# A change to a kernel

A Trainium2 kernel in Tile. Each change is traced through the code before it is run; then its result is given, and at the end why.

## The inputs

From the reference program:

~~~python
D_MODEL = 1024
BATCH = 1
SEQ = 256
DEPTH = 2
MLA_HEADS = 4
MLA_NOPE = 128
MLA_ROPE = 64
MLA_V = 128
MLA_Q_RANK = 384
MLA_KV_RANK = 256
ROPE_THETA = 10000.0
DIFF_HEADS = 4
DIFF_QK = 64
DIFF_V = 2 * DIFF_QK
MIX_WIDTH = MLA_HEADS * MLA_V + DIFF_HEADS * DIFF_V
IN_SIZES = (MLA_Q_RANK, MLA_KV_RANK, MLA_ROPE,
            DIFF_HEADS * 2 * DIFF_QK, DIFF_HEADS * 2 * DIFF_QK, DIFF_HEADS * DIFF_V)
IN_COLS = MLA_Q_RANK + MLA_KV_RANK + MLA_ROPE + 3 * DIFF_HEADS * 2 * DIFF_QK
NUM_BUCKETS = 32
MAX_DISTANCE = 128
D_FF_DENSE = 2816
N_EXPERTS = 8
TOP_K = 2
D_FF_EXPERT = 3584
N_DENSE = (DEPTH + 1) // 2
N_MOE = DEPTH // 2
DN_ALPHA = (2 * DEPTH) ** 0.25
DN_BETA = (8 * DEPTH) ** -0.25
BLOCK_Q = 128
PLE_DIM = 256
N_EVEN = (DEPTH + 1) // 2
N_ODD = DEPTH // 2
RG_WIDTH = 512
RG_BLOCKS = 8
RG_BLOCK = RG_WIDTH // RG_BLOCKS
RG_CONV = 4
RG_C = 8.0
ML_HEADS = 4
ML_HEAD_DIM = 128
ML_WIDTH = ML_HEADS * ML_HEAD_DIM
ML_CONV = 4
ML_CHUNK = 64
AT_HEADS = 16
def setup_inputs(seed=0):
    out = dict(first_inputs(seed))
    for name, value in second_inputs(seed + 1).items():
        if name != "x":
            out[name + "_2"] = value
    return out
def setup_inputs(seed=0):
    import zlib
    import numpy as np
    out = dict(_drawn_inputs(seed))
    spreads = {}
    factors = {'mla_q_norm': 8.0,
     'mla_kv_norm': 8.0,
     'diff_lambda': 2.745,
     'diff_norm': 6.262,
     'norm_ple_2': 5.795,
     'rg_b_a_2': 8.0,
     'rg_b_x_2': 8.0,
     'ml_conv_b_2': 7.6,
     'at_q_norm_2': 8.0,
     'at_k_norm_2': 8.0,
     'at_sinks_2': 52.279,
     'ff_conv_b_2': 4.494}
    for name, (base, spread) in spreads.items():
        noise = np.random.default_rng([zlib.crc32(name.encode()), seed]).standard_normal(out[name].shape)
        drawn = base * np.exp(spread * noise) if base else spread * noise
        out[name] = __import__('jax').numpy.asarray(drawn.astype(out[name].dtype))
    for name, factor in factors.items():
        out[name] = (out[name] * factor).astype(out[name].dtype)
    return out
~~~

## The kernel

This version passes the check below. Parts that the changes do not touch are left out, as marked.

~~~python
import heapq
import math
from contextlib import ExitStack
import concourse.bass as bass
import concourse.tile as tile
from concourse import mybir
from concourse._compat import with_exitstack
F32 = mybir.dt.float32
F32R = mybir.dt.float32r
I32 = mybir.dt.int32
AF = mybir.ActivationFunctionType
ALU = mybir.AluOpType
AX = mybir.AxisListType
ADD, SUB, MUL, MAX = ALU.add, ALU.subtract, ALU.mult, ALU.max
P = 128
D = 1024
KD = D // P
S = 256
NT = S // P
DN_ALPHA = 4.0 ** 0.25
LAMBDA_INIT = [0.8 - 0.6 * math.exp(-0.3 * l) for l in range(2)]
C_COLS = 704
CW = 352
FF_DENSE = 2816
FF_EXP = 3584
N_EXP = 8
NEG = -1e30
MAGIC = 0x5F3759DF
RAW_BUFS, W_BUFS, S_BUFS, X_BUFS, ROW_BUFS, SM_BUFS = 5, 4, 40, 8, 2, 20
EXP_FLOATS = 3 * D * FF_EXP
CST = {}
def _cst_layout():
    at = 0
    for name, n in (("ident", 128), ("mask", 256), ("band", 256), ("uincl", 128), ("ustrict", 128),
                    ("sstrict", 128), ("ones", 128), ("iota", 256), ("ropetm", 128), ("tri", 128),
                    ("invf", 32)):
        CST[name] = (at, at + n)
        at += n
    return at
CST_COLS = _cst_layout()
PP = {}
def _pp_layout():
    at = 0
    for name, n in (("dnorm", 2), ("hy_b", 16), ("rg_w", 16), ("rg_b", 4), ("rg_ba", 4), ("rg_bx", 4),
                    ("rg_lam", 4), ("ml_w", 32), ("ml_b", 8), ("ml_n", 4), ("ff_w", 144), ("ff_b", 48)):
        PP[name] = (at, at + n)
        at += n
    return at
PP_COLS = _pp_layout()
ROWS = ["ln1_g0", "ln1_b0", "ln2_g0", "ln2_b0", "ln1_g1", "ln1_b1", "ln2_g1", "ln2_b1",
        "mix0", "ffn0", "ple0", "mix1", "ffn1", "ple1", "c0", "c1", "hyvo", "misc"]
class Ops:
    def __init__(self, nc, tc, sb, psum, wpack, rows):
        self.nc, self.tc, self.sb, self.psum = nc, tc, sb, psum
        self.wpack, self.rows = wpack, rows
        self.at = 0
        self.ahead, self.parts, self.ready = [], [], []
        self.clock, self.seq, self.pending = 0, 0, []
    def later(self, n, fn, *args):
        self.seq += 1
        heapq.heappush(self.pending, (self.clock + n, self.seq, fn, args))
    def tick(self):
        self.clock += 1
        while self.pending and self.pending[0][0] <= self.clock:
            _, _, fn, args = heapq.heappop(self.pending)
            fn(*args)
    def drain(self):
        while self.pending:
            self.clock = max(self.clock, self.pending[0][0])
            _, _, fn, args = heapq.heappop(self.pending)
            fn(*args)
    def prefetch(self, n, F):
        self.ahead = [self.raw(F) for _ in range(n)]
    def raw(self, F):
        if self.ahead:
            t = self.ahead.pop(0)
            assert t.shape[-1] == F
            return t
        t = self.sb.tile([P, 2048], F32, tag="raw", name="raw", bufs=RAW_BUFS)
        self.nc.sync.dma_start(t[:, :F], self.wpack[self.at:self.at + P * F].rearrange("(p f) -> p f", p=P))
        self.at += P * F
        return t[:, :F]
    def split(self, src, hi, lo):
        self.nc.scalar.copy(hi, src)
        self.nc.vector.tensor_tensor(lo, src, hi.bitcast(F32), op=SUB)
    def wsplit(self, src):
        n = src.shape[-1]
        hi = self.sb.tile([P, 1024], F32R, tag="wh", name="wh", bufs=W_BUFS)
        lo = self.sb.tile([P, 1024], F32R, tag="wl", name="wl", bufs=W_BUFS)
        self.split(src, hi[:, :n], lo[:, :n])
        return hi[:, :n], lo[:, :n]
    def _split_next(self, F, n):
        if not self.parts:
            raw = self.raw(F)
            self.parts = [raw[:, c:min(F, c + n)] for c in range(0, F, n)]
        return self.wsplit(self.parts.pop(0))
    def half(self, F, n=1024):
        return self.ready.pop(0) if self.ready else self._split_next(F, n)
    def presplit(self, count, F, n=1024):
        for _ in range(count):
            self.ready.append(self._split_next(F, n))
    def mm3(self, out, lh, ll, rh, rl, start, stop):
        self.nc.tensor.matmul(out, ll, rh, start=start, stop=False)
        self.nc.tensor.matmul(out, lh, rl, start=False, stop=False)
        self.nc.tensor.matmul(out, lh, rh, start=False, stop=stop)
    def ps(self, name="ps"):
        return self.psum.tile([P, 512], F32, tag="ps", name=name, bufs=8)
    def slot(self, dt=F32, name="s"):
        return self.sb.tile([P, 512], dt, tag="s", name=name, bufs=S_BUFS)
    def xtile(self, dt=F32, name="x"):
        return self.sb.tile([P, D], dt, tag="x", name=name, bufs=X_BUFS)
    def row(self, name, n=D):
        t = self.sb.tile([P, D], F32, tag="row", name="row_" + name, bufs=ROW_BUFS)
        i = ROWS.index(name)
        src = self.rows[i:i + 1, :n]
        self.nc.gpsimd.dma_start(t[:, :n], bass.AP(tensor=src.tensor, offset=src.offset, ap=[[0, P], [1, n]]))
        return t[:, :n]
    def small(self, n, name="sm", dt=F32):
        return self.sb.tile([P, 32], dt, tag="sm", name=name, bufs=SM_BUFS)[:, :n]
    def rsqrt(self, v, m, eps, scale=1.0, final=1.0):
        nc = self.nc
        c = (256.0 / 3.0) / final
        w = self.small(m, "rs_w")
        nc.vector.tensor_scalar(w, v, -scale * c * c, -eps * c * c, op0=MUL, op1=ADD)
        y = self.small(m, "rs_y")
        nc.vector.tensor_scalar(y.bitcast(I32), w.bitcast(I32), -0.5, float(MAGIC - 2 ** 30), op0=MUL, op1=ADD)
        z = self.small(m, "rs_z")
        def residual():
            if m == 1:
                nc.vector.scalar_tensor_tensor(z, y, w, y, op0=MUL, op1=MUL)
            else:
                nc.vector.tensor_tensor(z, y, y, op=MUL)
                nc.vector.tensor_tensor(z, z, w, op=MUL)
        residual()
        nc.vector.scalar_tensor_tensor(y, z, 3.0, y, op0=ADD, op1=MUL)
        residual()
        nc.vector.scalar_tensor_tensor(z, z, 40.0 / 3.0, z, op0=ADD, op1=MUL)
        nc.vector.scalar_tensor_tensor(y, z, 80.0, y, op0=ADD, op1=MUL)
        return y
    def new_xT(self, name):
        return XT([self.slot(F32R, f"{name}{i}").rearrange("p (k s) -> p k s", k=2) for i in range(8)])
    def to_xT(self, y, t, X, ident):
        nc = self.nc
        c = slice(t * P, (t + 1) * P)
        for g in range(2):
            pt = self.ps("ptr")
            for k in range(4):
                nc.tensor.transpose(pt[:, k * P:(k + 1) * P], y[:, (4 * g + k) * P:(4 * g + k + 1) * P], ident)
            for h in range(2):
                p3 = pt[:, h * S:(h + 1) * S].rearrange("p (k q) -> p k q", k=2)
                self.split(p3, X.hi[2 * g + h][:, :, c], X.lo[2 * g + h][:, :, c])
    def gemm(self, lhs, parts, nt, head=0, mid=None, skew=0):
        seq = []
        for banks, ks, first, last, w, done in parts:
            kh = 1024 // w
            for i in range(0, len(ks), 2 * kh):
                grp = ks[i:i + 2 * kh]
                for j in range(0, len(grp), kh):
                    kk = grp[j:j + kh]
                    seq.append((banks, kk, w, len(grp) * w, kh * w, first, last, done if kk[-1] == ks[-1] else None))
        held = []
        N = len(seq)
        def emit(items, ts):
            for t in ts:
                for (banks, kk, w, _, _, first, last, _), hi, lo in items:
                    for j, k in enumerate(kk):
                        lh, ll = lhs(k, t)
                        self.mm3(banks[t][:, :w], lh, ll, hi[:, j * w:(j + 1) * w], lo[:, j * w:(j + 1) * w],
                                 k == first, k == last)
# ... lines 170 to 187 left out
    def banks(self, nt=NT):
        return [self.ps("pg") for _ in range(nt)]
    def gemm_cm(self, hi, lo, K, X, out):
        for k in range(K):
            self.mm3(out, hi[:, k * P:(k + 1) * P], lo[:, k * P:(k + 1) * P], X.Hk(k), X.Lk(k), k == 0, k == K - 1)
class XT:
    def __init__(self, tiles):
        self.hi, self.lo = tiles[:4], tiles[4:]
    def Hk(self, k):
        return self.hi[k // 2][:, k % 2, :]
    def Lk(self, k):
        return self.lo[k // 2][:, k % 2, :]
    def __call__(self, k, t):
        c = slice(t * P, (t + 1) * P)
        return self.Hk(k)[:, c], self.Lk(k)[:, c]
class Pairs(XT):
    def __init__(self, hi, lo):
        self.hi, self.lo = ([s.rearrange("p (k s) -> p k s", k=2) for s in v] for v in (hi, lo))
@with_exitstack
def net_kernel(ctx, tc, a, out, taps=None, upto=99):
    nc = tc.nc
    v, act, pe = nc.vector, nc.scalar, nc.tensor
    sb = ctx.enter_context(tc.tile_pool(name="sb", bufs=1))
    psum = ctx.enter_context(tc.tile_pool(name="psum", bufs=1, space=bass.MemoryType.PSUM))
    dram = ctx.enter_context(tc.tile_pool(name="dram", bufs=1, space=bass.MemoryType.DRAM))
    o = Ops(nc, tc, sb, psum, a["wpack"], a["rows"])
    ALLK = list(range(KD))
# ... lines 215 to 219 left out
    def tap(name, ap):
        if taps and name in taps:
            nc.gpsimd.dma_start(taps[name], ap)
    X0 = o.new_xT("x0T")
    for g in range(2):
        xin = sb.tile([P, 4, S], F32, tag="raw", name="xin", bufs=RAW_BUFS)
# ... lines 226 to 228 left out
    cst = sb.tile([P, CST_COLS], F32, tag="cst", name="cst")
    act.dma_start(cst, a["cst"])
    pp = sb.tile([P, PP_COLS], F32, tag="pp", name="pp")
    act.dma_start(pp, a["pp"])
    C = {k: cst[:, u:w] for k, (u, w) in CST.items()}
    Q = {k: pp[:, u:w] for k, (u, w) in PP.items()}
    ident = C["ident"]
    x0 = [o.xtile(name=f"x_{t}") for t in range(NT)]
    bias = sb.tile([P, 4, S], F32, tag="bias", name="bias")
    def bias_rows():
        for t in range(NT):
            nc.gpsimd.dma_start(x0[t], a["x"][tsl(t), :])
        oneh = o.slot(name="oneh")
        nc.gpsimd.dma_start(oneh[:33, :384], a["oneh"])
        relb = o.small(4, "relb")
        v.memset(relb[32:33, :], NEG)
        nc.gpsimd.dma_start(relb[:32, :], a["relb"])
        pb = o.ps("pbias")
        pe.matmul(pb[:4, :384], relb[:33, :], oneh[:33, :384], start=True, stop=True)
        brow = o.slot(name="brow")
        v.tensor_copy(brow[:4, :384], pb[:4, :384])
        bdram = dram.tile([4, 384], F32, tag="bd", name="bdram")
        nc.gpsimd.dma_start(bdram, brow[:4, :384])
        flip = o.slot(name="flip")
        nc.gpsimd.dma_start(flip[:, :P], a["flip"])
        bf = [o.slot(name="bf") for _ in range(2)]
        for g in range(2):
            nc.gpsimd.dma_start(pair(bf[g]), bass.AP(tensor=bdram.tensor, offset=bdram.offset + 768 * g,
                                                     ap=[[1, P], [384, 2], [1, S]]))
        def finish():
            for g in range(2):
                pb = o.ps("pbias")
                pe.matmul(pb, flip[:, :P], bf[g], start=True, stop=True)
                v.tensor_copy(bias[:, 2 * g:2 * g + 2, :], pair(pb))
        o.later(8, finish)
    class LayerNorm:
        def __init__(self, x, gname, bname):
            self.x, self.out, self.st = x, [None] * NT, [None] * NT
            self.G, self.B = o.row(gname), o.row(bname)
        def acc(self, t, n, bank):
            if self.out[t] is None:
                self.out[t], self.st[t] = o.xtile(name="r"), o.small(12, "bn")
            r = self.out[t][:, nsl(n)]
            v.scalar_tensor_tensor(r, self.x[t][:, nsl(n)], DN_ALPHA, bank, op0=MUL, op1=ADD)
            self.stat(t, n)
        def stat(self, t, n):
            v.bn_stats(self.st[t][:, n * 6:(n + 1) * 6], self.out[t][:, nsl(n)])
        def fin(self, t):
            r = self.out[t]
            mv = o.small(2, "mv")
            v.bn_aggr(mv, self.st[t])
            rstd = o.rsqrt(mv[:, 1:2], 1, 1e-5)
            for n in range(2):
                c = nsl(n)
                v.scalar_tensor_tensor(r[:, c], r[:, c], mv[:, 0:1], self.G[:, c], op0=SUB, op1=MUL)
                v.scalar_tensor_tensor(r[:, c], r[:, c], rstd, self.B[:, c], op0=MUL, op1=ADD)
            return r
    class RmsNorm:
        def __init__(self, x, gname, comb=None):
            self.x, self.out, self.ss, self.y = x, [None] * NT, [None] * NT, [None] * NT
            self.G = o.row(gname)
            self.comb = comb or (lambda dst, t, n, bank: v.tensor_tensor(dst, x[t][:, nsl(n)], bank, op=ADD))
        def acc(self, t, n, bank):
            if self.out[t] is None:
                self.out[t] = o.xtile(name="xn")
            self.comb(self.out[t][:, nsl(n)], t, n, bank)
            self.stat(t, n)
        def stat(self, t, n):
            if self.ss[t] is None:
                self.ss[t], self.y[t] = o.small(3, "rss"), o.xtile(name="rmy")
            act.activation(self.y[t][:, nsl(n)], self.out[t][:, nsl(n)], AF.Square, scale=1.0 / 32,
                           accum_out=self.ss[t][:, n:n + 1])
        def fin(self, t):
            y, ss = self.y[t], self.ss[t]
            v.tensor_tensor(ss[:, 2:3], ss[:, 0:1], ss[:, 1:2], op=ADD)
            rstd = o.rsqrt(ss[:, 2:3], 1, 1e-6)
            for n in range(2):
                c = nsl(n)
                v.scalar_tensor_tensor(y[:, c], self.out[t][:, c], rstd, self.G[:, c], op0=MUL, op1=MUL)
            return y
    def boundary(norm, accs, nxt):
        X = o.new_xT("nT")
        accs(0)
        y0 = norm.fin(0)
        if nxt:
            o.presplit(2, *nxt)
        o.to_xT(y0, 0, X, ident)
        accs(1)
        y1 = norm.fin(1)
        return X, lambda: o.to_xT(y1, 1, X, ident)
    def proj(lhs, K, norm, nxt, mid=None):
        b = [o.banks(), o.banks()]
        ks = list(range(K))
        def first():
            for t in range(NT):
                o.later(2, norm.acc, t, 0, b[0][t])
        o.gemm(lhs, [(b[0], ks, 0, K - 1, 512, first), (b[1], ks, 0, K - 1, 512, None)], NT,
               head=4 if mid else 0, mid=mid, skew=4)
        o.drain()
        return boundary(norm, lambda t: norm.acc(t, 1, b[1][t]), nxt)
    def proj_late(lhs, early, late, norm, nxt):
        b = [o.banks(), o.banks()]
        o.gemm(lhs, [(b[0], early, early[0], -1, 512, None), (b[1], early, early[0], -1, 512, None)], NT)
        o.drain()
        o.gemm(lhs, [(b[0], late, -1, late[-1], 512, None), (b[1], late, -1, late[-1], 512, None)], NT, skew=4)
        def accs(t):
            for n in range(2):
                norm.acc(t, n, b[n][t])
        return boundary(norm, accs, nxt)
    def softmax_exp(e, mx, den, bias_col):
        act.activation(e, e, AF.Exp, bias=bias_col, accum_out=den)
    def mixer1(l, X, mid):
        mg = o.new_xT("mgT")
        Gc = o.row(f"c{l}", 640)
        lamr = o.row("misc")
        ls = o.small(8, "lam")
        dng = o.small(1, "dng")
        def lam_chain():
            lt = o.slot(name="lamt")
            for j in range(2):
                u = l * S + 2 * j * 64
                v.tensor_tensor(lt[:, j * 64:(j + 1) * 64], lamr[:, u:u + 64], lamr[:, u + 64:u + 128], op=MUL)
                v.tensor_reduce(ls[:, j:j + 1], lt[:, j * 64:(j + 1) * 64], axis=AX.X, op=ADD)
            act.activation(ls[:, 2:4], ls[:, 0:2], AF.Exp)
            v.tensor_tensor(ls[:, 4:5], ls[:, 3:4], ls[:, 2:3], op=SUB)
            v.tensor_scalar(ls[:, 5:6], ls[:, 4:5], LAMBDA_INIT[l], None, op0=SUB)
            v.tensor_scalar(dng, Q["dnorm"][:, l:l + 1], 1.0 - LAMBDA_INIT[l], None, op0=MUL)
        neglam = ls[:, 5:6]
        cs = [o.xtile(name=f"c{t}") for t in range(NT)]
        ss = o.small(4, "css")
        for n in range(2):
            bc = o.banks()
            o.gemm(X, [(bc, ALLK, 0, KD - 1, CW, None)], NT, head=4 if n == 0 and mid else 0, mid=mid)
            def copy_c(n=n, bc=bc):
                for t in range(NT):
                    if n == 0:
                        act.copy(cs[t][:, :CW], bc[t][:, :CW])
                    else:
                        v.tensor_copy(cs[t][:, CW:C_COLS], bc[t][:, :CW])
            o.later(2, copy_c)
# ... lines 369 to 371 left out
        CQ, CKV = Pairs(*cq), Pairs(*ckv)
# ... lines 373 to 397 left out
        def c_transpose(t):
            c, cols = cs[t], tsl(t)
            pa, pb = o.ps("pca"), o.ps("pcb")
            for k in range(3):
                pe.transpose(pa[:, k * P:(k + 1) * P], c[:, k * P:(k + 1) * P], ident)
            pe.transpose(pa[:, 384:512], krs[t][:, 0:128], ident)
            for k in range(2):
                pe.transpose(pb[:, k * P:(k + 1) * P], c[:, 384 + k * P:384 + (k + 1) * P], ident)
            def evac():
                o.split(pair(pa[:, :S]), CQ.hi[0][:, :, cols], CQ.lo[0][:, :, cols])
                o.split(pa[:, S:384], CQ.hi[1][:, 0, cols], CQ.lo[1][:, 0, cols])
                o.split(pair(pb[:, :S]), CKV.hi[0][:, :, cols], CKV.lo[0][:, :, cols])
                v.tensor_copy(krz[0:64, 0, cols], pa[0:64, 384:512])
                v.tensor_copy(krz[64:128, 1, cols], pa[64:128, 384:512])
# ... lines 412 to 418 left out
        def put_dqk(ch, pc):
            if ch < 4:
                act.copy(dq[ch // 2][:, hsl(ch % 2)], pc)
            else:
                z = pair(kz[ch - 4])
                act.copy(z[0:64, 0, :], pc[0:64, :])
                v.tensor_copy(z[64:128, 1, :], pc[64:128, :])
# ... lines 426 to 434 left out
        def diff_logits(h, t):
            L = P * (t + 1)
            pl = o.ps("pdl")
            pl3 = pair(pl[:, :2 * L])
            z = pair(kz[h])
            pe.matmul(pl3, dq[h // 2][:, (h % 2) * S + t * P:(h % 2) * S + (t + 1) * P], z[:, :, :L], start=True, stop=True)
            e = pair(o.slot(name="de")[:, :2 * L])
            mx = o.small(8, "dmx")
# ... lines 443 to 449 left out
        def diff_mix(h, t, e, mx):
            v.reciprocal(mx[:, 6:8], mx[:, 4:6])
            v.tensor_tensor(mx[:, 7:8], mx[:, 7:8], neglam, op=MUL)
            v.tensor_scalar(e[:, 1, :], e[:, 1, :], mx[:, 7:8], None, op0=MUL)
            v.scalar_tensor_tensor(e[:, 0, :], e[:, 0, :], mx[:, 6:7], e[:, 1, :], op0=MUL, op1=ADD)
            o.later(1, diff_transpose, h, t, e)
        def diff_transpose(h, t, e):
            L = P * (t + 1)
            pt = o.ps("pdt")
            for b in range(t + 1):
                pe.transpose(pt[:, tsl(b)], e[:, 0, tsl(b)], ident)
            aT = o.slot(name="daT")[:, :L]
            act.copy(aT, pt[:, :L])
            o.later(1, diff_pv, h, t, aT)
        def diff_pv(h, t, aT):
            if pos[t] is None:
                pos[t] = o.ps("pdo")
            for b in range(t + 1):
                pe.matmul(pos[t][:, tsl(h)], aT[:, tsl(b)], dv[b][:, tsl(h)], start=b == 0, stop=b == t)
            done[t] += 1
            if done[t] == 4:
                o.later(1, diff_norm, t)
        def diff_norm(t):
            po = pos[t]
            sq = o.slot(name="dsq")
            s4 = o.small(4, "ds4")
            for h in range(4):
                act.activation(sq[:, tsl(h)], po[:, tsl(h)], AF.Square, scale=P ** -0.5, accum_out=s4[:, h:h + 1])
            r4 = o.rsqrt(s4, 4, 1e-5)
            v.tensor_tensor(heads(sq, 4), heads(po, 4), r4[:, :, None].to_broadcast([P, 4, P]), op=MUL)
            o.later(1, diff_outT, t, sq)
        def diff_outT(t, sq):
            pt = o.ps("pdT")
            for h in range(4):
                pe.transpose(pt[:, tsl(h)], sq[:, tsl(h)], ident)
            for g in range(2):
                p3 = pair(pt[:, hsl(g)])
                hi, lo = mg.hi[2 + g][:, :, tsl(t)], mg.lo[2 + g][:, :, tsl(t)]
                act.activation(hi, p3, AF.Copy, scale=dng)
                v.scalar_tensor_tensor(lo, p3, dng, hi.bitcast(F32), op0=MUL, op1=SUB)
# ... lines 490 to 496 left out
        def put_dv():
            for t in range(NT):
                act.copy(dv[t], bv[t])
# ... lines 500 to 507 left out
        def put_qr():
            tq = o.slot(name="tq")
            b2 = [P, 2, S]
            v.tensor_tensor(pair(qr), pair(pqr[0]), cosT[:, 0:1, :].to_broadcast(b2), op=MUL)
            v.tensor_tensor(pair(tq), pair(pqr[1]), cosT[:, 1:2, :].to_broadcast(b2), op=MUL)
            v.tensor_tensor(qr, qr, tq, op=ADD)
        for g in range(4):
# ... lines 515 to 519 left out
            if g < 2:
                pqr.append(pq)
                if g == 1:
                    o.later(1, put_qr)
            else:
                o.later(1, lambda g=g, pq=pq: act.copy(qn[g - 2], pq))
            o.tick()
# ... lines 527 to 540 left out
        def put_vm():
            for t in range(NT):
                act.copy(vm[t], bv2[t])
# ... lines 544 to 548 left out
        def mla_logits(h, t, pT):
            L = P * (t + 1)
            u = (h % 2) * S
            pl = o.ps("pml")[:, :L]
            pe.matmul(pl, qn[h // 2][:, u + t * P:u + (t + 1) * P], kn[h // 2][:, u:u + L], start=True, stop=False)
            pe.matmul(pl, qr[:, (h // 2) * S + t * P:(h // 2) * S + (t + 1) * P], krz[:, h % 2, :L], start=False, stop=True)
            e = o.slot(name="me")[:, :L]
            mx = o.small(4, "mmx")
# ... lines 557 to 561 left out
        def mla_norm(h, t, e, mx, pT):
            v.reciprocal(mx[:, 3:4], mx[:, 2:3])
            v.tensor_scalar(e, e, mx[:, 3:4], None, op0=MUL)
            o.later(0.5, mla_transpose, h, t, e, pT)
        def mla_transpose(h, t, e, pT):
            L = P * (t + 1)
            pt = o.ps("pmt")
            for b in range(t + 1):
                pe.transpose(pt[:, tsl(b)], e[:, tsl(b)], ident)
            act.copy(pT[:, 0:128] if t == 0 else pT[:, 128:384], pt[:, :L])
            o.later(0.5, mla_pv, h, t, pT)
        def mla_pv(h, t, pT):
            g, j = divmod(h, 2)
            if pmo[g] is None:
                pmo[g] = o.ps("pmo")
            for b in range(t + 1):
                src = pT[:, 0:128] if t == 0 else pT[:, 128 + b * P:128 + (b + 1) * P]
                pe.matmul(pmo[g][:, j * S + t * P:j * S + (t + 1) * P], vm[b][:, tsl(h)], src, start=b == 0, stop=b == t)
            mdone[g] += 1
            if mdone[g] == 4:
                o.later(0.5, lambda: o.split(pair(pmo[g]), mg.hi[g], mg.lo[g]))
# ... lines 583 to 591 left out
    def ffn_up(lhs, F, nt, mid=None):
        hT = {}
        def unit(ci, w, pg, pu):
            sg = [None] * nt
            pt = [None] * nt
            def silu():
                for t in range(nt):
                    sg[t] = o.slot(name="sg")
                    act.activation(sg[t][:, :w], pg[t][:, :w], AF.Silu)
            def mul():
                for t in range(nt):
                    v.tensor_tensor(sg[t][:, :w], sg[t][:, :w], pu[t][:, :w], op=MUL)
            def transpose():
                for t in range(nt):
                    pt[t] = o.ps("pht")
                    for b in range(w // P):
                        pe.transpose(pt[t][:, tsl(b)], sg[t][:, tsl(b)], ident)
            def evac():
                for t in range(nt):
                    hi, lo = o.slot(F32R, "hh"), o.slot(F32R, "hl")
                    o.split(pt[t][:, :w], hi[:, :w], lo[:, :w])
                    hT[ci, t] = hi, lo
            return silu, mul, transpose, evac
        for ci, c0 in enumerate(range(0, F, 512)):
# ... lines 616 to 618 left out
            first = ci == 0 and mid
            o.gemm(lhs, [(pg, ALLK, 0, KD - 1, w, None)], nt, head=4 if first else 0, mid=mid if first else None)
            o.later(2, silu)
            o.gemm(lhs, [(pu, ALLK, 0, KD - 1, w, None)], nt)
# ... lines 623 to 625 left out
        def get(k, t):
            hi, lo = hT[k // 4, t]
            return hi[:, tsl(k % 4)], lo[:, tsl(k % 4)]
        return get
    def moe(x, X):
# ... lines 631 to 668 left out
        pp_ = o.ps("ppos")
        nc.tensor.matmul(pp_[:, 0:8], C["ustrict"], sel[:, 0:8], start=True, stop=True)
        nc.tensor.matmul(pp_[:, 8:16], C["ones"], sel[:, 0:8], start=True, stop=False)
        nc.tensor.matmul(pp_[:, 8:16], C["ustrict"], sel[:, 8:16], start=False, stop=True)
        nc.tensor.matmul(pp_[:, 16:24], C["ones"], sel[:, 0:8], start=True, stop=False)
        nc.tensor.matmul(pp_[:, 16:24], C["ones"], sel[:, 8:16], start=False, stop=True)
        cnt = o.small(2, "cnt")
        v.tensor_reduce(cnt[:, 0:1], pp_[:, 16:24], axis=AX.X, op=MAX)
# ... lines 677 to 687 left out
        def rest(e, at):
            dd, xg, sg, hs, y, dt = z2[0], z2[1:3], z2[3], z2[4:11], z2[11:13], z2[13]
            def weights():
                nonlocal at
                for c in range(2):
                    w = w2[wn[0] % 3]
                    wn[0] += 1
                    src = a["wpack"][at:at + P * 2048].rearrange("(p f) -> p f", p=P)
                    nc.sync.dma_start(w, src[:, c * D:(c + 1) * D])
                    yield w
                at += P * 2048
# ... lines 699 to 707 left out
            for ch in range(FF_EXP // 512):
# ... lines 709 to 718 left out
                for b in range(4):
                    nc.tensor.transpose(p2[2][:, b * P:(b + 1) * P], sg[:, b * P:(b + 1) * P], ident)
                v.tensor_copy(hs[ch], p2[2])
            K = FF_EXP // P
# ... lines 723 to 731 left out
            for t in range(NT):
                nc.tensor.transpose(p2[2][:, t * P:(t + 1) * P], dd[:, t * P:(t + 1) * P], ident)
            v.tensor_copy(dt[:, :S], p2[2][:, :S])
            for t in range(NT):
                for n in range(2):
                    c = slice(n * 512, (n + 1) * 512)
                    nc.tensor.matmul(p2[3], dt[:, t * P:(t + 1) * P], y[n], start=True, stop=True)
                    v.scalar_tensor_tensor(r[t][:, c], p2[3], gate[:, t * 8 + e:t * 8 + e + 1], r[t][:, c], op0=MUL, op1=ADD)
        at0 = o.at
        o.prefetch(RAW_BUFS - 2, 2048)
        most = nc.values_load(cnti[0:1, 0:1], min_val=0, max_val=S)
        tc.no_sync_barrier()
        with tc.If(most > P):
            for e in range(N_EXP):
                rest(e, at0 + e * EXP_FLOATS)
# ... lines 747 to 751 left out
        def dispatch(pr, at):
            dd, dt = o.slot(F32R, "dd"), o.slot(F32R, "dt")
            Xp = o.new_xT("xp")
            def onehot():
                for t in range(NT):
                    for j in range(2):
                        e = 2 * pr + j
                        v.tensor_scalar(dd[:, t * S + j * P:t * S + (j + 1) * P], C["iota"][:, :P],
                                        pos[:, t * 8 + e:t * 8 + e + 1], None, op0=ALU.is_equal)
            def gather(k2, src, dst, eng):
                pg = o.ps("pgat")
                for j in range(2):
                    k = 2 * k2 + j
                    for t in range(NT):
                        pe.matmul(pg[:, hsl(j)], src[t][:, tsl(k)], dd[:, hsl(t)], start=t == 0, stop=t == NT - 1)
                o.later(1, act.copy if eng == 0 else v.tensor_copy, dst[k2], pair(pg))
            def back():
                pt = o.ps("pdt")
                for j in range(2):
                    for t in range(NT):
                        pe.transpose(pt[:, j * S + t * P:j * S + (t + 1) * P],
                                     dd[:, t * S + j * P:t * S + (j + 1) * P].bitcast(F32), ident)
                o.later(1, act.copy, dt, pt)
            o.later(at, onehot)
# ... lines 776 to 780 left out
        def combine(e, dt, py):
# ... lines 782 to 786 left out
            def back(t, n):
                pc = o.ps("pcomb")
                lt = dt[:, j * S + t * P:j * S + (t + 1) * P]
                pe.matmul(pc, lt, yl[n], start=True, stop=False)
                pe.matmul(pc, lt, yh[n], start=False, stop=True)
                o.later(1, lambda: v.scalar_tensor_tensor(r[t][:, nsl(n)], pc, gate[:, t * 8 + e:t * 8 + e + 1],
                                                          r[t][:, nsl(n)], op0=MUL, op1=ADD))
            for t in range(NT):
                for n in range(2):
                    o.later(2, back, t, n)
        nxt = dispatch(0, 0)
        o.drain()
        K = FF_EXP // P
        for e in range(N_EXP):
            if e % 2 == 0:
                Xp, dt = nxt
            hT = ffn_up(lambda k, t: Xp(k, e % 2), FF_EXP, 1)
            if e % 2 and e + 1 < N_EXP:
# ... lines 805 to 829 left out
    def hy_mixer(X, mid):
# ... lines 831 to 841 left out
        def put_v():
            for t in range(NT):
                v.tensor_tensor(vv[t], bv[t], vo[:, :512], op=ADD)
# ... lines 845 to 876 left out
        def ml_rows(h):
            pR = o.ps("pR")
            bc = [P, P]
            for i, (ts, cum, mat) in enumerate(((0, nlogf, "uincl"), (0, logf, "sstrict"), (1, nlogf, "uincl"))):
                pe.matmul(pR[:, tsl(i)], z[:, ts * 8 + h:ts * 8 + h + 1].to_broadcast(bc), ident, start=True, stop=False)
                pe.matmul(pR[:, tsl(i)], cum[:, ts * 4 + h:ts * 4 + h + 1].to_broadcast(bc), C[mat], start=False, stop=True)
            o.later(1, ml_weights, h, pR)
        def ml_weights(h, pR):
            for t in range(NT):
                L = P * (t + 1)
                w = o.slot(name="mlw")[:, :L]
                i = t * 4 + h
                v.tensor_tensor(w, pR[:, P * t:P * t + L], C["mask"][:, S - L:S], op=ADD)
                v.tensor_reduce(mt[:, i:i + 1], w, axis=AX.X, op=MAX)
                v.tensor_scalar(nm[:, i:i + 1], mt[:, i:i + 1], -1.0, None, op0=MUL)
                act.activation(w, w, AF.Exp, bias=nm[:, i:i + 1])
                Ws[h, t] = w
        def ml_floor():
            pB = o.ps("pB")
            for t in range(NT):
                pe.matmul(pB[:, t * 4:(t + 1) * 4], C["uincl"], logf[:, t * 4:(t + 1) * 4], start=True, stop=True)
            v.tensor_tensor(mt[:, 0:8], mt[:, 0:8], pB[:, 0:8], op=ADD)
            act.activation(emn, mt[:, 0:8], AF.Exp, scale=-1.0)
# ... lines 900 to 907 left out
        def conv4(zt, acc, w, b):
            act.activation(acc, zt, AF.Identity, bias=b, scale=w[:, 3:4])
            for d in range(1, 4):
                v.scalar_tensor_tensor(acc[:, d:], zt[:, :S - d], w[:, 3 - d:4 - d], acc[:, d:], op0=MUL, op1=ADD)
        def put_z(ch, pz):
# ... lines 913 to 919 left out
            if ch < 4:
                conv4(zt, c2(xc, c), Q["rg_w"][:, c * 4:c * 4 + 4], Q["rg_b"][:, c:c + 1])
            else:
                c = ch - 8
                conv4(zt, c2(qk, c), Q["ml_w"][:, c * 4:c * 4 + 4], Q["ml_b"][:, c:c + 1])
        def chunk(ch):
            hi, lo = o.half(2048)
            pz = o.ps("pz")[:, :S]
            o.gemm_cm(hi, lo, KD, X, pz)
            o.later(2, put_z, ch, pz)
            o.tick()
        def rg_gate(c):
            pg = o.ps("prg")
            for j in range(2):
                pe.matmul(pg[:, hsl(j)], rgw[:, j * 512 + c * P:j * 512 + (c + 1) * P], c2(xc, c), start=True, stop=True)
            def sig():
                act.activation(c2(rr, c), pg[:, :S], AF.Sigmoid, bias=Q["rg_ba"][:, c:c + 1])
                act.activation(c2(ri, c), pg[:, S:], AF.Sigmoid, bias=Q["rg_bx"][:, c:c + 1])
            o.later(1, sig)
        def rg_exp():
            for c in range(4):
                act.activation(c2(aa, c), c2(rr, c), AF.Exp, scale=sp[:, 4 + c:5 + c])
                act.activation(c2(rr, c), c2(rr, c), AF.Tanh, scale=sp[:, 8 + c:9 + c])
        def rg_u(g):
            v.tensor_tensor(ri[g], ri[g], xc[g], op=MUL)
            v.tensor_tensor(xc[g], aa[g], aa[g], op=MUL)
            v.scalar_tensor_tensor(rr[g], xc[g], 1.0, rr[g], op0=ADD, op1=MUL)
            v.tensor_scalar(rr[g], rr[g], 2.0 ** -100, None, op0=MAX)
            act.activation(rr[g], rr[g], AF.Sqrt)
        def rg_scan(g):
            v.tensor_tensor(ri[g], ri[g], rr[g], op=MUL)
            for j in range(2):
                v.tensor_tensor_scan(rr[g][:, hsl(j)], aa[g][:, hsl(j)], ri[g][:, hsl(j)], 0.0, op0=MUL, op1=ADD)
        def rg_out(g):
            v.tensor_tensor(rr[g], rr[g], gg[g], op=MUL)
            o.split(pair(rr[g]), mg.hi[g], mg.lo[g])
        def silus():
            for s in qk:
                act.activation(s, s, AF.Silu)
# ... lines 959 to 972 left out
        def ml_logits(h, t):
            L = P * (t + 1)
            pq = o.ps("pqk")[:, :L]
            pe.matmul(pq, c2(qk, h)[:, tsl(t)], c2(qk, 4 + h)[:, :L], start=True, stop=True)
            sw = o.slot(name="sw")[:, :L]
            v.scalar_tensor_tensor(sw, pq, P ** -0.5, Ws[h, t], op0=MUL, op1=MUL, accum_out=dens[t][:, h:h + 1])
            o.later(1, ml_transpose, h, t, sw)
        def ml_transpose(h, t, sw):
            L = P * (t + 1)
            pt = o.ps("pswT")
            for b in range(t + 1):
                pe.transpose(pt[:, tsl(b)], sw[:, tsl(b)], ident)
            sT = o.slot(name="swT")[:, :L]
            act.copy(sT, pt[:, :L])
            o.later(1, ml_pv, h, t, sT)
        def ml_pv(h, t, sT):
            if pns[t] is None:
                pns[t] = o.ps("pnum")
            for b in range(t + 1):
                pe.matmul(pns[t][:, tsl(h)], sT[:, tsl(b)], vv[b][:, tsl(h)], start=b == 0, stop=b == t)
            done[t] += 1
            if done[t] == 4:
                o.later(1, ml_norm, t)
# ... lines 996 to 1012 left out
        def ml_outT(t, hm):
            pt = o.ps("phT")
            for h in range(4):
                pe.transpose(pt[:, tsl(h)], hm[:, tsl(h)], ident)
            for h in range(4):
                g = Q["ml_n"][:, h:h + 1]
                hi, lo = mg.hi[2 + h // 2][:, h % 2, tsl(t)], mg.lo[2 + h // 2][:, h % 2, tsl(t)]
                act.activation(hi, pt[:, tsl(h)], AF.Copy, scale=g)
                v.scalar_tensor_tensor(lo, pt[:, tsl(h)], g, hi.bitcast(F32), op0=MUL, op1=SUB)
# ... lines 1022 to 1028 left out
        def put_o():
            for t in range(NT):
                v.tensor_tensor(so[t], bo[t], vo[:, 512:], op=ADD)
                act.activation(so[t], so[t], AF.Sigmoid)
# ... lines 1033 to 1037 left out
        while any(f is rg_out for _, _, f, _ in o.pending):
            o.tick()
        return mg
    def ple_pre(l):
# ... lines 1042 to 1054 left out
        def put():
            for t in range(NT):
                for n in range(2):
                    act.copy(res[t][:, nsl(n)], pb[t][n])
        o.later(1, put)
        return res
    def conv_ffn(l, X, norm, nxt):
        hh = [o.slot(F32R, "fh") for _ in range(12)]
        hl = [o.slot(F32R, "fl") for _ in range(12)]
        def unit(ch, pz):
            i = l * 24 + ch
            w = Q["ff_w"][:, i * 3:i * 3 + 3]
            acc = o.slot(name="facc")
            g, h = acc[:, :S], acc[:, S:]
            act.activation(g, pz[0], AF.Identity, bias=Q["ff_b"][:, i:i + 1], scale=w[:, 2:3])
            for d in range(1, 3):
                v.scalar_tensor_tensor(g[:, d:], pz[0][:, :S - d], w[:, 2 - d:3 - d], g[:, d:], op0=MUL, op1=ADD)
            act.activation(g, g, AF.Gelu_apprx_tanh)
            v.tensor_tensor(h, g, pz[1], op=MUL)
            o.split(h, hh[ch // 2][:, hsl(ch % 2)], hl[ch // 2][:, hsl(ch % 2)])
        for ch in range(24):
# ... lines 1076 to 1082 left out
            o.later(1, unit, ch, pz)
        return proj(Pairs(hh, hl), 24, norm, nxt)
    def ple_comb(x, pes):
        def comb(dst, t, n, bank):
            gt = o.slot(name="gt")
            act.activation(gt, bank, AF.Sigmoid)
            v.tensor_tensor(gt, gt, pes[t][:, nsl(n)], op=MUL)
            v.tensor_tensor(dst, x[t][:, nsl(n)], gt, op=ADD)
        return comb
    def rope2_tables():
# ... lines 1093 to 1104 left out
        for step in (2.0 ** -5, 2.0 ** -13, 2.0 ** -21, 0.0):
            part = math.floor(left / step) * step if step else left
            left -= part
            v.scalar_tensor_tensor(ang, kk, -part, ang, op0=MUL, op1=ADD)
# ... lines 1109 to 1125 left out
    def swa_mixer(X, mid):
# ... lines 1127 to 1138 left out
        def rope(dst, src, t, qk, n):
            T = [tab[:, ((t * 2 + qk) * 4 + i) * 32:((t * 2 + qk) * 4 + i + 1) * 32][:, None, :].to_broadcast([P, n, 32])
                 for i in range(4)]
            s3, d3 = (ap.rearrange("p (h d) -> p h d", d=64) for ap in (src, dst))
            tm = o.slot(name="rtmp")[:, :n * 64].rearrange("p (h d) -> p h d", d=64)
            v.tensor_tensor(d3[:, :, :32], s3[:, :, :32], T[0], op=MUL)
            v.tensor_tensor(tm[:, :, :32], s3[:, :, 32:], T[1], op=MUL)
            v.tensor_tensor(d3[:, :, 32:], s3[:, :, 32:], T[2], op=MUL)
            v.tensor_tensor(tm[:, :, 32:], s3[:, :, :32], T[3], op=MUL)
            v.tensor_tensor(d3[:, :, :32], d3[:, :, :32], tm[:, :, :32], op=SUB)
            v.tensor_tensor(d3[:, :, 32:], d3[:, :, 32:], tm[:, :, 32:], op=ADD)
# ... lines 1150 to 1166 left out
        def k_transpose(t, kd):
            pt = o.ps("pakT")
            for h in range(4):
                pe.transpose(pt[:, tsl(h)], kd[:, tsl(h)], ident)
            def evac():
                for h in range(4):
                    zz = pair(kz[h])
                    act.copy(zz[0:64, 0, tsl(t)], pt[0:64, tsl(h)])
                    v.tensor_copy(zz[64:128, 1, tsl(t)], pt[64:128, tsl(h)])
            o.later(1, evac)
        def put_q(n, t, b):
            sq = o.slot(name="qsq")
            act.activation(sq, b, AF.Square, scale=0.125)
            i = t * 16 + n * 8
            v.tensor_reduce(sc[:, i:i + 8], heads(sq, 8), axis=AX.X, op=ADD)
            qr = o.slot(name="aqr")
            rope(qr, b, t, 0, 8)
            rq[n, t] = o.rsqrt(sc[:, i:i + 8], 8, 1e-6, final=0.125)
            o.later(1.5, q_transpose, n, t, qr)
        def q_transpose(n, t, qr):
            pt = o.ps("paqT")
            for j in range(4):
                pe.transpose(pt[:, tsl(j)], qr[:, tsl(j)], ident)
            qs[n, t] = o.slot(name="aqT")
            o.later(0.5, lambda: act.copy(qs[n, t], pt))
        pao, adone = [None] * 4, [0] * 4
        def at_logits(j, t, pTs):
            L = P * (t + 1)
            pl = pair(o.ps("pal")[:, :2 * L])
            pe.matmul(pl, qs[j // 4, t][:, tsl(j % 4)], pair(kz[j // 2])[:, :, :L], start=True, stop=True)
            e = pair(o.slot(name="ae")[:, :2 * L])
            mk = C["mask"][:, P:] if t == 0 else C["band"]
            mx = o.small(10, "amx")
            sk = snk[:, 2 * j:2 * j + 2]
# ... lines 1201 to 1211 left out
        def at_norm(j, t, e, mx, pTs):
            v.tensor_tensor(mx[:, 4:6], mx[:, 4:6], mx[:, 6:8], op=ADD)
            v.reciprocal(mx[:, 8:10], mx[:, 4:6])
            for i in range(2):
                v.tensor_scalar(e[:, i, :], e[:, i, :], mx[:, 8 + i:9 + i], None, op0=MUL)
            o.later(0.6, at_transpose, j, t, e, pTs)
        def at_transpose(j, t, e, pTs):
            L = P * (t + 1)
            pt = o.ps("paT")
            for i in range(2):
                for b in range(t + 1):
                    pe.transpose(pt[:, i * L + b * P:i * L + (b + 1) * P], e[:, i, tsl(b)], ident)
            pT = o.slot(name="apT")
            act.copy(pT[:, :2 * L], pt[:, :2 * L])
            o.later(0.6, at_pv, j, t, pT)
        def at_pv(j, t, pT):
            L = P * (t + 1)
# ... lines 1229 to 1244 left out
        for n in range(2):
            bq = o.banks()
            o.gemm(X, [(bq, ALLK, 0, KD - 1, 512, None)], NT)
            for t in range(NT):
                o.later(1 + t, put_q, n, t, bq[t])
            base = 5 if n == 0 else 5
            for i in range(8):
                o.later(base + 0.5 * i, at_logits, 4 * n + i // 2, 1 - i % 2, None)
        while adone[0] < 4 or adone[1] < 4:
            o.tick()
        o.tick()
        return mg
    def taps2(n, x):
        tap(f"x{n}", x[0])
        tap(f"x{n}b", x[1])
    def body():
        bias_rows()
        w512, wcm, wc = (2048, 1024), (2048, 1024), (4 * CW, 2 * CW)
        late4, early4 = [0, 1, 2, 3], [4, 5, 6, 7]
        def flush(norm, mid):
            mid()
            return norm.out
        x, X, mid = x0, X0, None
        for l in range(2):
            mg = mixer1(l, X, mid)
            norm = LayerNorm(x, f"ln1_g{l}", f"ln1_b{l}")
            X, mid = proj_late(mg, early4, late4, norm, w512 if upto >= 1 + 2 * l and l == 0 else None)
            x = norm.out
            taps2(1 + 2 * l, x)
            if upto < 1 + 2 * l:
                mid()
                return x
            if l == 0:
                hT = ffn_up(X, FF_DENSE, NT, mid)
                norm = LayerNorm(x, "ln2_g0", "ln2_b0")
                X, mid = proj(hT, FF_DENSE // P, norm, wc if upto >= 2 else None)
                x = norm.out
                taps2(2, x)
                if upto < 2:
                    mid()
                    return x
        mid()
        r = moe(x, X)
        pes = ple_pre(0) if upto >= 4 else None
        ln = LayerNorm(None, "ln2_g1", "ln2_b1")
        ln.out = r
        ln.st = [o.small(12, "bn") for _ in range(NT)]
        norm = RmsNorm(None, "mix0")
        norm.out = r
        def accs(t):
            for n in range(2):
                ln.stat(t, n)
            ln.fin(t)
            for n in range(2):
                norm.stat(t, n)
        X, mid = boundary(norm, accs, w512 if upto >= 4 else None)
        x = r
        taps2(4, x)
        for l in range(2):
            if upto < 4 + 3 * l:
                mid()
                return x
            if l == 0:
                mg = hy_mixer(X, mid)
            else:
                mg = swa_mixer(X, mid)
            norm = RmsNorm(x, f"ffn{l}")
            X, mid = proj_late(mg, [0, 1, 2, 3], [4, 5, 6, 7], norm, wcm if upto >= 5 + 3 * l else None)
            x = norm.out
            taps2(5 + 3 * l, x)
            if upto < 5 + 3 * l:
                mid()
                return x
            if l == 1:
                pes = ple_pre(1)
            mid()
            norm = RmsNorm(x, f"ple{l}")
            X, mid = conv_ffn(l, X, norm, w512 if upto >= 6 + 3 * l else None)
            x = norm.out
            taps2(6 + 3 * l, x)
            if upto < 6 + 3 * l:
                mid()
                return x
            if l == 0:
                norm = RmsNorm(x, "mix1", ple_comb(x, pes))
                X, mid = proj(X, KD, norm, w512 if upto >= 7 else None, mid)
                x = norm.out
                taps2(7, x)
        comb = ple_comb(x, pes)
        xo = [o.xtile(name="xo") for _ in range(NT)]
        b = [o.banks(), o.banks()]
        def last(t, n):
            dst = xo[t][:, nsl(n)]
            comb(dst, t, n, b[n][t])
            nc.sync.dma_start(out[tsl(t), nsl(n)], dst)
        def first():
            for t in range(NT):
                o.later(2, last, t, 0)
        o.gemm(X, [(b[0], ALLK, 0, KD - 1, 512, first), (b[1], ALLK, 0, KD - 1, 512, None)], NT, head=4, mid=mid, skew=4)
        o.drain()
        for t in range(NT):
# ... lines 1346 to 1351 left out
def _tm(W, k0, kn, c0, cn):
    return W[k0 * P:(k0 + kn) * P, c0:c0 + cn].reshape(kn, P, cn).transpose(1, 0, 2).reshape(P, kn * cn)
def _cm(W, chunks):
    K = W.shape[0] // P
    return [W[:, c].reshape(K, P, P).transpose(1, 0, 2).reshape(P, K * P) for c in chunks]
def _gemm_blocks(W, K, c0, w):
    kper = 2048 // w
    return [_tm(W, k, min(kper, K - k), c0, w) for k in range(0, K, kper)]
def _swiglu_blocks(wg, wu, wd, F):
    out = []
    for c0 in range(0, F, 512):
        w = min(512, F - c0)
        out += _gemm_blocks(wg, KD, c0, w) + _gemm_blocks(wu, KD, c0, w)
    return out + _gemm_blocks(wd, F // P, 0, 512) + _gemm_blocks(wd, F // P, 512, 512)
def _expert_blocks(wg, wu, wd):
    out = []
    for c0 in range(0, FF_EXP, 512):
        out += _gemm_blocks(wg, KD, c0, 512) + _gemm_blocks(wu, KD, c0, 512)
    return out + [_tm(wd, k, 2, 0, D) for k in range(0, FF_EXP // P, 2)]
def _blocks(np, i):
    cat = lambda bs: np.concatenate(bs, axis=1)
    out = []
    def mixer1(l):
        W = i["w_in"][l]
# ... lines 1376 to 1399 left out
    def ple(l):
        out.append(_tm(i["ple_w_proj_2"][l], 0, 2, 0, D))
    def mix_out(W):
        for k0 in (0, 4):
            for n in range(2):
                out.append(_tm(W, k0, 4, n * 512, 512))
    def proj(W, K):
        for n in range(2):
            out.extend(_gemm_blocks(W, K, n * 512, 512))
    def ffn(l):
        W = i["ff_w_up_2"][l]
        for c in range(24):
            out.append(cat(_cm(W, [slice(c * P, (c + 1) * P), slice(3072 + c * P, 3072 + (c + 1) * P)])))
        proj(i["ff_w_down_2"][l], 24)
        proj(i["ple_w_gate_2"][l], KD)
    ple(0)
    W = i["hy_w_in_2"][0]
# ... lines 1417 to 1425 left out
    W = i["at_w_qkv_2"][0]
# ... lines 1427 to 1432 left out
def _constants(np):
# ... lines 1434 to 1437 left out
    def put(name, v):
        u, w = CST[name]
        c[:, u:w] = v
    put("ident", p == j)
    put("mask", np.where(j2 <= P + p, 0.0, NEG))
    put("band", np.where((j2 > p) & (j2 <= p + P), 0.0, NEG))
# ... lines 1444 to 1476 left out
    def put(name, v):
        u, w = PP[name]
        pp[:, u:w] = v
    def cols(v):
        return v.reshape(-1, P).T
# ... lines 1482 to 1496 left out
    def row(name, v):
        rows[ROWS.index(name), :v.size] = v.reshape(-1)
# ... lines 1499 to 1522 left out
def kernel(**inputs):
    import numpy as np
    import concourse.bacc as bacc
    from concourse.bass_utils import run_bass_kernel_spmd
    nc = bacc.Bacc("TRN2", target_bir_lowering=False, num_devices=1)
    m = _layout(np, {k: np.asarray(v) for k, v in inputs.items()})
    arrays, args = {}, {}
    for name, v in m.items():
        v = np.ascontiguousarray(v)
        arrays[f"in_{name}"] = v
        args[name] = nc.dram_tensor(f"in_{name}", v.shape, mybir.dt.from_np(v.dtype), kind="ExternalInput").ap()
    out = nc.dram_tensor("out_0_dram", (S, D), F32, kind="ExternalOutput").ap()
    with tile.TileContext(nc) as tc:
        net_kernel(tc, args, out)
    r = run_bass_kernel_spmd(nc, [arrays], core_ids=[0])
    return r.results[0]["out_0_dram"].reshape(1, S, D)
~~~

## The check

Each version is built for the chip and then run in the instruction-level simulator with its race detector on. The run must end, and the outputs must be finite and agree with the reference within bounds. A version can fail by a data race, a semaphore race, a deadlock, NaN or inf, wrong values, a read of memory that it has not written, or a refusal by the build. The simulator fills memory that was never written with NaN and refuses most reads of bytes that still belong to an earlier tile. Tile gives a tile its slot at its first write; tiles of one tag take their slots in the order in which the code first writes them, while other ready work may be reordered; a deadlock over slots is found when the kernel is built.

## Change 1, to the kernel above

~~~diff
--- before.py
+++ after.py
@@ -281,7 +281,7 @@
             for n in range(2):
                 c = nsl(n)
                 v.scalar_tensor_tensor(r[:, c], r[:, c], mv[:, 0:1], self.G[:, c], op0=SUB, op1=MUL)
-                v.scalar_tensor_tensor(r[:, c], r[:, c], rstd, self.B[:, c], op0=MUL, op1=ADD)
+                self.end = v.scalar_tensor_tensor(r[:, c], r[:, c], rstd, self.B[:, c], op0=MUL, op1=ADD)
             return r
     class RmsNorm:
         def __init__(self, x, gname, comb=None):
@@ -304,17 +304,18 @@
             rstd = o.rsqrt(ss[:, 2:3], 1, 1e-6)
             for n in range(2):
                 c = nsl(n)
-                v.scalar_tensor_tensor(y[:, c], self.out[t][:, c], rstd, self.G[:, c], op0=MUL, op1=MUL)
+                self.end = v.scalar_tensor_tensor(y[:, c], self.out[t][:, c], rstd, self.G[:, c], op0=MUL, op1=MUL)
             return y
     def boundary(norm, accs, nxt):
         X = o.new_xT("nT")
         accs(0)
         y0 = norm.fin(0)
-        if nxt:
-            o.presplit(2, *nxt)
-        o.to_xT(y0, 0, X, ident)
-        accs(1)
-        y1 = norm.fin(1)
+        with tc.issue_after(norm.end.ins):
+            o.to_xT(y0, 0, X, ident)
+            if nxt:
+                o.presplit(2, *nxt)
+            accs(1)
+            y1 = norm.fin(1)
         return X, lambda: o.to_xT(y1, 1, X, ident)
     def proj(lhs, K, norm, nxt, mid=None):
         b = [o.banks(), o.banks()]
~~~

### Trace

1. The diff, hunk by hunk.
- `LayerNorm.fin`: the second `scalar_tensor_tensor` of the loop over `n` now has its return value stored in `self.end`. Operands `r[:, c]`, `rstd`, `self.B[:, c]` are unchanged.
- `RmsNorm.fin`: the single `scalar_tensor_tensor` of the loop is stored in `self.end` in the same way.
- `boundary`: `o.to_xT(y0, 0, X, ident)` moves ahead of `o.presplit(2, *nxt)`. Both, with `accs(1)` and `norm.fin(1)`, now stand inside `with tc.issue_after(norm.end.ins):`. Tags touched are "ps" (two `ptr` banks), "s" (the `nT` tiles), "raw", "wh", "wl", "x" and "sm". No shape, bufs count or index changes.

2. Is `norm.end` written before it is read? In `boundary`, `y0 = norm.fin(0)` runs before the `with` line. Each `fin` has a loop `for n in range(2)`: n=0 sets `self.end`, n=1 overwrites it, so the name holds the write of columns 512 to 1023 for t=0. The callers pass `LayerNorm` (ln1, ln2_g0) or `RmsNorm` (mix0, ffn, ple, mix1). The call after `moe` passes `accs` that uses `ln.fin(t)`, but the object given as `norm` is the `RmsNorm`, and its own `fin(0)` sets `norm.end`. Every path has the attribute.

3. Does the second `fin` disturb the open block? `norm.fin(1)` rebinds `norm.end` while the block is open. The argument `norm.end.ins` was evaluated on entry, so the block keeps the t=0 instruction. Instructions traced inside come later than it, so no instruction gets an edge to itself. The returned lambda's `to_xT(y1, 1, ...)` runs after the block and gets no edge.
The builder's return object needs an `.ins` field; the printed lines hold no other use of it. The call `issue_after(ins)` does take an instruction, so this is a small residual risk, with nothing pointing to a refusal.

4. Which instructions get the edge? The named one is on the Vector engine, so the edges go to Vector instructions in the block: the `lo` subtractions of `split` (from `to_xT` and from `presplit`), the Vector parts of `accs(1)`, and the chain of `fin(1)`. ScalarE copies, PE transposes and DMAs get none. For `to_xT`, 2 groups times 2 halves give 4 subtractions; they read `pt`, whose transposes read `y0`, so they already followed the end of `fin(0)`. The really new constraints are on the two `presplit` subtractions and on the t=1 arithmetic.

5. Can the new order make a cycle? The question is whether the `end` instruction waits, through any chain, on something in the block.
`end` needs `rstd`, `self.out[0]` and the row; those need `accs(0)`, whose banks need the matmuls of the preceding `o.gemm`. Those matmuls need `wh`/`wl` pairs made by earlier `wsplit` calls. Does an earlier pair wait on a `presplit` pair? W_BUFS is 4 per tag, and the tiles of one tag are first written in code order, so the presplit pairs come after those of the gemm and wait for them, never the other way. The lines of `gemm` are partly left out, but `boundary` is called after `gemm` returns and after `o.drain()`, so its pairs are traced before these. The chain runs one way only.

6. The raw tiles. `presplit(2, F, n)` with (2048, 1024) takes one raw tile and cuts it in two parts; with (1408, 704) it does the same. Its raw slot is one of 5 and is released after both splits. Delaying that release until after `end` delays later weight DMAs. Do any of those feed `end`? They are later in `wpack`, since `self.at` only grows and `accs(1)` and `to_xT` call no `raw`. The weight sequence is therefore also unchanged by the swap: no consumer of `o.at`, `o.parts` or `o.ready` stands between the old and new places.

7. PSUM banks. In `proj_late` the four banks `b[n][t]` are live entering `boundary`. `accs(0)` reads the two of t=0. Then `to_xT` takes two `ptr` banks out of 8 slots. With all four `b` banks still held, 4 + 2 = 6 fits. The t=1 banks are freed by `accs(1)`, which now must follow `end`; `end` needs none of the `ptr` banks. In `proj`, `b[0][t]` is drained earlier, so pressure is lower. The order of "ps" first writes is unchanged, since `presplit` takes no bank.

8. The "s" tag. `new_xT` makes 8 names, first written inside `to_xT`. `accs(1)` with `ple_comb` makes two `gt` slots afterwards. That was also the old order; `presplit` takes only "raw", "wh" and "wl". So no sequence of first writes within a tag has moved at all.

9. The "x" tag with 8 slots. At the mix1 boundary, x holds 2, `pes` 2, and the new `xn`/`rmy` pairs 4, in total 8. Does any of them need a slot that the block's new edges withhold? The previous boundary's `rmy` tiles are freed by PE transposes run by the earlier `mid()`, and those precede the gemm that feeds `end` (here `mid` is passed into `proj`, traced within its `gemm`, before `drain` finishes). `y0` of the present boundary is freed by `to_xT`, which needs only `end` and banks. Nothing closes a loop.

10. Could a NoSync edge replace a needed wait? An in-block Vector instruction that reads what `end` wrote would be the case to fear, since the Trainium skill's Vector engine page says that program order does not make a same-engine read after write safe. `end` writes columns of `r` or `y` for t=0. In the block, `y0` is read by PE transposes alone; those get no added edge and keep their semaphore. `accs(1)` and `fin(1)` touch the t=1 tiles, `self.G` and `self.B` as reads, and new "sm" tiles. From `end` onward a LayerNorm block takes at most `bn`, `mv`, `rs_w`, `rs_y`, `rs_z`, five tiles; the case after `moe` takes `bn`, `mv`, three rsqrt tiles, `rss` and three more, nine. With 20 slots, the `rstd` that `end` reads is not recycled within the block.

11. ScalarE order. The `hi` copies for X may now come before the `presplit` copies on that queue. The X copies wait on transposes, hence on `end`; the presplit copies wait on a DMA. `end` waits on ScalarE only through `RmsNorm.stat` for t=0, traced earlier. In `accs(1)` the `Square` for t=1 follows a Vector add that follows `end`. No ScalarE instruction that `end` needs is placed behind one that needs `end` in traced order.

12. The dynamic branch. `tc.If(most > P)` and `tc.no_sync_barrier()` lie in `moe`. The `boundary` calls stand before `moe` or after it, so no edge joins an instruction inside the If to one outside.

13. Values. Every arithmetic operand is as before; the swap exchanges independent work, and `o.ready` still gets two pairs in the same order for the following `half`. Weighing it all: no fault was found. The riskiest new access is the delayed `lo` of `presplit` against the weight pool, closed by `end` depending only on pairs from the gemm traced earlier. The remaining risk is the builder's handling of `.ins`. The forecast is a pass.

Verdict before the run: it passes the check (chance of passing: 90 in 100).

### Result

The version deadlocked.

~~~text
DeadlockException: Deadlock detected!
Tile row_mix0_15715 (needed by I-15716, InstDMACopy from kernel.py::116) is waiting for a slot of tag 'row' of pool 'sb' (bufs=2); all of that tag's slots are held by row_ln2_b1_15711, row_ln2_g1_15709.
Tile raw_16298 (needed by I-16299, InstDMACopy from kernel.py::80) is waiting for a slot of tag 'raw' (without tag= or offset=, a tile's tag is its name) of pool 'sb' (bufs=5); all of that tag's slots are held by raw_15778, raw_15845, raw_15994, raw_16096, raw_16192.
Tile wh_15996 (needed by I-15998, InstTensorCopy from kernel.py::84) is waiting for a slot of tag 'wh' (without tag= or offset=, a tile's tag is its name) of pool 'sb' (bufs=4); all of that tag's slots are held by wh_15780, wh_15784, wh_15847, wh_15851.
If the tiles on a line above must be live at the same time, raise bufs= for their tag or give some of them another tag.
  line 1536, in kernel: with tile.TileContext(nc) as tc:
~~~

## Trying a fix

`ROW_BUFS` is 2, and `row_ln2_g1` and `row_ln2_b1` fill tag `row`, so the DMA of `row_mix0` waits until `ln.fin(1)` has had its last read of one of them. At the boundary after `moe`, `ln.fin(1)` runs inside `accs(1)`, which change 1 put under `with tc.issue_after(norm.end.ins):`. Its Vector instructions thus follow `end`, the last write of `norm.fin(0)`. That write reads `self.G`, which is `row_mix0`: a cycle. The `presplit` subtractions also follow `end`, so the `raw` and `wh` lines are its backlog. A repair can take `ln.fin(1)` out from behind `end`. A third row would cost 4 KiB per partition, and the printed pools already sum to about 206 of the usable 208 KiB. Running both LayerNorms before `boundary` keeps the block whole; no other printed caller normalises with a second norm inside `accs`.

~~~diff
--- before.py
+++ after.py
@@ -1291,10 +1291,11 @@
         ln.out = r
         ln.st = [o.small(12, "bn") for _ in range(NT)]
+        for t in range(NT):
+            for n in range(2):
+                ln.stat(t, n)
+            ln.fin(t)
         norm = RmsNorm(None, "mix0")
         norm.out = r
         def accs(t):
-            for n in range(2):
-                ln.stat(t, n)
-            ln.fin(t)
             for n in range(2):
                 norm.stat(t, n)
~~~

Both LayerNorm rows are now last read before the block opens, by instructions that need nothing of `end`, so `row_mix0` gets its slot and `end` can run. Values stay the same: each row half still goes through LayerNorm before its `Square`. Tag `sm` gains no tile; only the order changes, and the t=0 temporaries free in turn. The order within tag `x` is unchanged. The remaining risk is a second cycle at another boundary through a left-out line. Chance of passing: 88 in 100.

The patched version passed the check.

The run confirms that the deadlock is gone in the check; the patched version was not run on a chip. The patch cures the fault. It gives up the edge from `norm.end` to the t=1 `LayerNorm` work at this one boundary, while `presplit`, the `lo` subtractions and the rest of `norm.fin(1)` keep theirs. No run tested the backlog reading or a third row.

## Why change 1 failed

The deciding rule is that a tile waits until one of the tiles that hold its tag's slots has had its last use, so it must not be that each of those tiles has a use ordered behind an instruction that needs the waiting tile. It follows from the message and from the edge that the block gives each Vector instruction traced in it. Before the change no such edge existed, and the t=1 `LayerNorm` could be ordered ahead of the writes of `norm.fin(0)` that read `row_mix0`.

On a chip. The build stops while the instructions are being ordered, so no program exists and nothing reaches a chip.

The trace in hindsight. Step 5 went wrong. It said `end` needs "`rstd`, `self.out[0]` and the row; those need `accs(0)`" and concluded "The chain runs one way only." It assumed the row was already there. No step counted the tag "row": the list in step 1 omits it, and steps 6 to 9 check "raw", "ps", "s" and "x".

Step 2 had the decisive case in hand, that `accs` after `moe` uses `ln.fin(t)` while `norm` is a different object, but used it only to settle the attribute. Step 10 named `self.G` and `self.B` "as reads" without asking which slots those reads hold. Step 12 dismissed this boundary by looking only at the If.

`ROW_BUFS`, the two `o.row` calls in `LayerNorm`, the one in `RmsNorm` and the printed `accs` would have shown it before the run.

Some smaller slips did not decide the result. Step 4's "already followed the end of `fin(0)`" holds by data only for g=1, since the g=0 transposes read columns 0 to 511, which the n=0 instruction writes before `end`; step 11's "hence on `end`" repeats this. Step 11's "only through `RmsNorm.stat`" overlooks the `Sigmoid` of `ple_comb`, which feeds `end` at the mix1 boundary. Step 8's "two `gt` slots" is one, since the `accs(1)` of `proj` calls `norm.acc` once, for n=1. Step 9's "run by the earlier `mid()`" holds only for the t=1 `rmy` tile, since the t=0 transposes are traced inside `boundary`. Step 13's "no fault was found" fell with step 5.

To carry over. When a change makes later-traced instructions follow a named one, list every tile that one needs, directly or upstream, with its tag's bufs, and check at each call site whether every tile that could free a slot it waits for has a use among the ordered instructions.
